# A change to a kernel

A Trainium2 kernel in Tile. Each change is traced through the code before it is run; then its result is given, and at the end why.

## The inputs

From the reference program:

~~~python
D_MODEL = 1024
BATCH = 1
SEQ = 256
DEPTH = 1
HEAD_DIM = 64
N_HEADS_MOBA = 8
N_HEADS_SB = 8
D_MOBA = N_HEADS_MOBA * HEAD_DIM
D_SB = N_HEADS_SB * HEAD_DIM
MOBA_BLOCK = 256
MOBA_TOP_K = 3
Q_CHUNK = 128
ROPE_THETA = 500000.0
ROPE_DIM = HEAD_DIM // 4
D_FF = 2816
FFN_RES = 0.5
EPS = 1e-6
D_IN = 3 * D_MOBA + 3 * D_SB + 2 * D_MODEL
NEG = -1e30
DEPTH_2 = 2
CHUNK = 64
N_MEM = 256
A_GROUPS = 4
A_GROUP_DIM = 128
A_WIDTH = A_GROUPS * A_GROUP_DIM
A_BLOCK = 128
FOX_HEADS = 8
FOX_HEAD_DIM = 64
FOX_WIDTH = FOX_HEADS * FOX_HEAD_DIM
Q_BLOCK = 128
POOL_WINDOWS = (2, 4, 8, 16)
POOL_GROUP_DIM = 128
POOL_WIDTH = len(POOL_WINDOWS) * POOL_GROUP_DIM
CONV_WIDTH = 512
CONV_K = 3
MIX_WIDTH = 1024
EVEN_IN = 2 * A_WIDTH + 3 * FOX_WIDTH + FOX_HEADS
ODD_IN = POOL_WIDTH + 3 * CONV_WIDTH
XA_HEADS = 4
XA_HEAD_DIM = 128
XA_WIDTH = XA_HEADS * XA_HEAD_DIM
D_FF_2 = -(-(8 * D_MODEL) // (3 * 256)) * 256
N_EVEN = (DEPTH_2 + 1) // 2
N_ODD = DEPTH_2 // 2
def setup_inputs(seed=0):
    out = dict(first_inputs(seed))
    for name, value in second_inputs(seed + 1).items():
        if name != "x":
            out[name + "_2"] = value
    return out
def setup_inputs(seed=0):
    import zlib
    import numpy as np
    out = dict(_drawn_inputs(seed))
    spreads = {}
    factors = {'b_gate': 8.0,
     'g_xa_2': 8.0,
     'g_mem_2': 5.558,
     'xa_gq_2': 8.0,
     'xa_gk_2': 8.0,
     'e_g_qn_2': 5.912,
     'e_g_kn_2': 5.207,
     'o_s_pool_2': 2.95}
    for name, (base, spread) in spreads.items():
        noise = np.random.default_rng([zlib.crc32(name.encode()), seed]).standard_normal(out[name].shape)
        drawn = base * np.exp(spread * noise) if base else spread * noise
        out[name] = __import__('jax').numpy.asarray(drawn.astype(out[name].dtype))
    for name, factor in factors.items():
        out[name] = (out[name] * factor).astype(out[name].dtype)
    return out
~~~

## The kernel

This version passes the check below. Parts that the changes do not touch are left out, as marked.

~~~python
import heapq
import math
from contextlib import ExitStack
import numpy as np
import concourse.bass as bass
import concourse.tile as tile
from concourse import mybir
from concourse._compat import with_exitstack
F32 = mybir.dt.float32
F32R = mybir.dt.float32r
I32 = mybir.dt.int32
AF = mybir.ActivationFunctionType
ALU = mybir.AluOpType
AX = mybir.AxisListType
NEG = -(2.0 ** 100)
EPS = 1e-6
NR, NH, NS, NX = 3, 5, 18, 6
OFF, NSPL, OFFM = 100, 4, 50
NWARM, D_HOLD = 16, 4500.0
P_SB, P_MO, P_FX = 5000.0, 5200.0, 2800.0
D_NORM, D_MEM, D_SB1, D_SB2, D_ROPE, D_SM1, D_SM2, D_FIN = 3400.0, 8000.0, 3600.0, 2200.0, 3500.0, 3200.0, 1600.0, 2000.0
D_GV, P_GV = 6500.0, 1500.0
D_CU1, D_N2, D_N1, D_V, D_FF, D_GM2, D_SC, D_GM, P_MEM = 2000.0, 4200.0, 3000.0, 1800.0, 3500.0, 4000.0, 1.0, 8000.0, 1000.0
D_KC, D_QC, D_AUG, D_U1, D_U2, D_CUM = 5000.0, 5500.0, 6000.0, 5000.0, 1400.0, 3000.0
SW = 528
VEC_ROWS = {}
# ... lines 27 to 31 left out
NVEC = _r
C_ID, C_MN, C_MT, C_GE, C_LE, C_ONE, C_FR, NCST = 0, 128, 384, 640, 768, 896, 1024, 1032
C_B0, C_B1, C_BX, NBAND = 0, 512, 1024, 1088
TRACE = None
CUR = ['']
def _constants():
    i = np.arange(128)
    c = np.zeros((128, NCST), np.float32)
    c[:, C_ID:C_ID + 128] = np.eye(128)
    for r in range(2):
        c[:, C_MN + r * 128:C_MN + (r + 1) * 128] = np.where(i[None, :] > i[:, None], NEG, 0.0)
        c[:, C_MT + r * 128:C_MT + (r + 1) * 128] = np.where(i[:, None] >= i[None, :], NEG, 0.0)
    c[:, C_GE:C_GE + 128] = i[:, None] >= i[None, :]
    c[:, C_LE:C_LE + 128] = i[:, None] <= i[None, :]
    c[:, C_ONE:C_ONE + 128] = 1.0
    c[:, C_FR:C_FR + 8] = (np.float32(500000.0) ** (-np.arange(8, dtype=np.float32) * np.float32(2.0) / np.float32(16)))[None]
    return c
def _bands():
    i = np.arange(128)
    c = np.zeros((128, NBAND), np.float32)
    s, t = i[:, None], i[None, :]
    for g, w in enumerate((2, 4, 8, 16)):
        inside = (s <= t) & (s > t - w)
        cnt = np.minimum(t + 1, w)
        c[:, C_B0 + g * 128:C_B0 + (g + 1) * 128] = inside / cnt - (s == t)
        c[:, C_B1 + g * 128:C_B1 + (g + 1) * 128] = inside / float(w) - (s == t)
        tt = np.arange(16)[None, :] + 128
        c[:, C_BX + g * 16:C_BX + (g + 1) * 16] = (s > tt - w) / float(w)
    return c
@with_exitstack
def tile_net(ctx: ExitStack, tc: tile.TileContext, I: dict, out: bass.AP):
    nc = tc.nc
    act, dve, pool, pe = nc.scalar, nc.vector, nc.gpsimd, nc.tensor
    cst = ctx.enter_context(tc.tile_pool(name="cst", bufs=1))
    wrp = ctx.enter_context(tc.tile_pool(name="wr", bufs=NR))
    whp = ctx.enter_context(tc.tile_pool(name="wh", bufs=NH))
    xp = ctx.enter_context(tc.tile_pool(name="xp", bufs=NX))
    slp = ctx.enter_context(tc.tile_pool(name="sl", bufs=NS))
    smp = ctx.enter_context(tc.tile_pool(name="sm", bufs=24))
    psb = ctx.enter_context(tc.tile_pool(name="psb", bufs=5, space=bass.MemoryType.PSUM))
    psz = ctx.enter_context(tc.tile_pool(name="psz", bufs=3, space=bass.MemoryType.PSUM))
    def S(name="s"):
        return slp.tile([128, SW], F32, tag="s", name=name)
    def SR(name="r"):
        t = slp.tile([128, SW], F32, tag="s", name=name)
        return t.bitcast(F32R)[:, 0:512].rearrange("p (a t) -> p a t", a=2)
    def X4(name="x4"):
        return xp.tile([128, 4, 2, 256], F32R, tag="x", name=name)
    def sm(name="m"):
        return smp.tile([128, 16], F32, tag="m", name=name)
    def PS(name="b"):
        return psb.tile([128, 512], F32, tag="b", name=name)
    def PZ(name="z"):
        return psz.tile([128, 512], F32, tag="z", name=name)
    clock, seq, events = [0.0], [0], []
    def at(delay, fn):
        seq[0] += 1
        heapq.heappush(events, (clock[0] + delay, seq[0], fn))
    def fire():
        due, _, fn = heapq.heappop(events)
        clock[0] = max(clock[0], due)
        fn()
    def poll():
        while events and events[0][0] <= clock[0]:
            fire()
    def co(gen, delay=0.0):
        tok = [False]
        def step():
            try:
                d = next(gen)
            except StopIteration:
                tok[0] = True
                return
            at(d, step)
        if delay:
            at(delay, step)
        else:
            step()
        return tok
    def need(*toks):
        for t in toks:
            while not t[0]:
                fire()
    def mm(o, l, r, start=True, stop=True):
        n = 1
        for d in r.shape[1:]:
            n *= d
        clock[0] += n / 2.4 * (1 if n >= 256 and r.dtype == F32R else 4)
        i = pe.matmul(o, l, r, start=start, stop=stop)
        if TRACE is not None:
            import sys as _s
            f = _s._getframe(1)
            TRACE[i.ins.name] = (f.f_code.co_name, f.f_lineno, CUR[0])
    def tbs(tb):
        return slice(tb * 128, tb * 128 + 128)
    ctx.enter_context(tc.manual_schedule(engines={mybir.EngineType.PE}))
    def XF(name="xf"):
        return xp.tile([128, 2048], F32, tag="x", name=name)
    plan = []
    def plan_cols(key, w, cols, kb=8):
        n = 2048 // kb
        for c in cols:
            plan.append((key, w[:, c * n:(c + 1) * n].rearrange("(k p) c -> p k c", p=128), kb))
    def plan_rows(key, w, order=None):
        for r in order or range(w.shape[0] // 256):
            plan.append((key, w[r * 256:(r + 1) * 256, :].rearrange("(k p) c -> p k c", p=128), 2))
    def plan_ffn(key, wg, wu, wd):
        for p in range(11):
            plan_cols(key + "g", wg, [p])
            plan_cols(key + "u", wu, [p])
        plan_rows(key + "d", wd)
    EORDER = [2, 3, 0, 1]
# ... lines 144 to 154 left out
    for l in range(2):
        if l == 0:
# ... lines 157 to 162 left out
            plan_rows("ewout", I["e_w_out_2"][0], EORDER)
        else:
            w = I["o_w_in_2"][0]
            plan_cols("zc", w, [0, 1])
# ... lines 167 to 175 left out
        plan_ffn(f"s{l}", I["w_gate_2"][l], I["w_up_2"][l], I["w_down_2"][l])
    st = {"load": 0, "split": 0, "get": 0, "done": 0}
    raw, split = {}, {}
    def load_next():
        i = st["load"]
        if i >= len(plan):
            return
        st["load"] += 1
        key, ap, kb = plan[i]
        t = wrp.tile([128, 2048], F32, tag="w", name=f"w_{key}{i}")
        d = t.rearrange("p (k c) -> p k c", k=kb)
        if i:
            nc.sync.dma_start(d, ap)
        else:
            nc.sync.dma_start(d[:, 0:4, :], ap[:, 0:4, :])
            nc.sync.dma_start(x[1], xin[1])
            nc.sync.dma_start(d[:, 4:8, :], ap[:, 4:8, :])
        raw[i] = t
    def split_next():
        i = st["split"]
        if i >= len(plan):
            return
        st["split"] += 1
        key, ap, kb = plan[i]
        t = raw.pop(i)
        hl = whp.tile([128, 2, 2048], F32R, tag="h", name=f"h_{key}{i}")
# ... lines 202 to 204 left out
        for c in range(NSPL):
            s = slice(c * (2048 // NSPL), (c + 1) * (2048 // NSPL))
            act.activation(hi[:, s], t[:, s], AF.Copy)
            dve.tensor_sub(lo[:, s], t[:, s], hi[:, s].bitcast(F32))
        tc.cur_priority = p0
        split[i] = (hi.rearrange("p (k c) -> p k c", k=kb), lo.rearrange("p (k c) -> p k c", k=kb))
    def get(key):
        i = st["get"]
        assert plan[i][0] == key, (plan[i][0], key)
        while st["split"] <= i:
            fire()
        st["get"] += 1
        CUR[0] = f"{key}{i}"
        return split.pop(i)
    def done(n=1):
        for _ in range(n):
            st["done"] += 1
            while st["split"] < min(st["done"] + NH, st["load"]):
                split_next()
                load_next()
    def mm_ws(o, W, jj, aT, m=128):
        hi, lo = W
        nk = hi.shape[1]
        cs = slice(jj * m, jj * m + m)
        for k in range(nk):
            xh, xl = aT(k)[:, 0, :], aT(k)[:, 1, :]
            mm(o, hi[:, k, cs], xh, k == 0, False)
            mm(o, hi[:, k, cs], xl, False, False)
            mm(o, lo[:, k, cs], xh, False, k == nk - 1)
            poll()
    def mm_nat(o, W, aT, tb):
        hi, lo = W
        nk = hi.shape[1]
        for k in range(nk):
            xh, xl = aT(k)[:, 0, tbs(tb)], aT(k)[:, 1, tbs(tb)]
            mm(o, xh, hi[:, k, :], k == 0, False)
            mm(o, xh, lo[:, k, :], False, False)
            mm(o, xl, hi[:, k, :], False, k == nk - 1)
            poll()
    def mm_rows(acc, W, kk, a, tb, n, first, last):
        hi, lo = W
        ah, al = a[:, 0, tbs(tb)], a[:, 1, tbs(tb)]
        ns = slice(n * 512, (n + 1) * 512)
        mm(acc, ah, hi[:, kk, ns], first, False)
        mm(acc, ah, lo[:, kk, ns], False, False)
        mm(acc, al, hi[:, kk, ns], False, last)
        poll()
    def nat_skew(key, aT, toks):
        W = [get(key), get(key)]
        bk = [PS("pn"), PS("pn")]
        for tb in range(2):
            need(toks[tb])
            for i in range(2):
                mm_nat(bk[tb][:, i * 256:(i + 1) * 256], W[i], aT, tb)
            if tb == 1:
                done(2)
            yield bk[tb]
    def nat_piece(key, aT):
        W = get(key)
        bk = PS("pn")
        for tb in range(2):
            mm_nat(bk[:, tb * 256:(tb + 1) * 256], W, aT, tb)
        done()
        return bk
    def ws_piece(key, aT):
        W = get(key)
        bk = PS("pw")
        for jj in range(2):
            mm_ws(bk[:, jj * 256:jj * 256 + 256], W, jj, aT)
        done()
        return bk
    def tail(W, aT, accs, started, coef, post, atoks=None):
        n = len(W)
        toks = []
        order = [(h, i) for i in range(n) for h in range(2)] if atoks else [(h, i) for h in range(2) for i in range(n)]
        for tb in range(2):
            for h, i in order:
                if atoks:
                    need(atoks[tb][i])
                for kk in range(2):
                    mm_rows(accs[tb][h], W[i], kk, aT(2 * i + kk), tb, h, not started and i == 0 and kk == 0,
                            i == n - 1 and kk == 1)
                if i == n - 1:
                    s = slice(h * 512, (h + 1) * 512)
                    with tc.high_priority():
                        if coef == 1.0:
                            dve.tensor_add(x[tb][:, s], accs[tb][h], x[tb][:, s])
                        else:
                            dve.scalar_tensor_tensor(x[tb][:, s], accs[tb][h], coef, x[tb][:, s], ALU.mult, ALU.add)
            toks.append(co(post(tb)))
        nxt["tok"] = toks
        if "stt" in nxt:
            a, b = nxt["sqr"], nxt["stt"]
            def held():
                with tc.issue_after(a.ins), tc.issue_after(b.ins):
                    done(n)
            at(D_HOLD, held)
        else:
            done(n)
    def out_proj(key, n, aT, post, atoks=None, mid=()):
        accs = [[PS("acc"), PS("acc")] for _ in range(2)]
        W = [get(key), get(key)]
        if n == 4:
            for tb in range(2):
                for i in range(2):
                    for kk in range(2):
                        for h in range(2):
                            mm_rows(accs[tb][h], W[i], kk, aT(2 * i + kk), tb, h, i == 0 and kk == 0, False)
                    if tb == 1:
                        done()
            need(*mid)
            W = [get(key), get(key)]
            tail(W, lambda k: aT(4 + k), accs, True, 1.0, post)
        else:
            tail(W, aT, accs, False, 1.0, post, atoks)
    x = [cst.tile([128, 1024], F32, name=f"x{tb}") for tb in range(2)]
    xin = I["x"].rearrange("o (b p) d -> (o b) p d", p=128)
    act.preload_act_table_set("silu_and_others")
    ck = cst.tile([128, NCST], F32, name="ck")
    for i in range(2):
        nc.sync.dma_start(x[0][:, i * 512:(i + 1) * 512], xin[0][:, i * 512:(i + 1) * 512])
    nc.sync.dma_start(ck[:, 0:128], I["cst"][:, 0:128])
    def bcast(dst, src, n):
        nc.sync.dma_start(dst, src.rearrange("(o n) -> o n", o=1).broadcast_to([128, n]))
    def gains(src):
        g = [S("g")[:, 0:512], S("g")[:, 0:512]]
        for i in range(2):
            bcast(g[i], src[i * 512:(i + 1) * 512], 512)
        return g
    g1 = gains(I["ffn1_norm"][0])
    for _ in range(NR):
        load_next()
    vec = cst.tile([128, NVEC], F32, name="vec")
    pos_i = cst.tile([128, 2], I32, name="pos_i")
    def late_loads():
        nc.sync.dma_start(ck[:, 128:NCST], I["cst"][:, 128:NCST])
        nc.sync.dma_start(vec, I["vec"])
        nc.gpsimd.dma_start(pos_i, I["positions"].rearrange("o (b p) -> (o p) b", p=128))
    ident = ck[:, C_ID:C_ID + 128]
    cr = cst.tile([128, 640], F32R, name="cr")
    mhalf = cst.tile([128, 16], F32, name="mhalf")
    dve.memset(mhalf, -0.5)
    def col(name, i=0):
        r, c = VEC_ROWS[name]
        return vec[:, r + i:r + i + 1]
    def transposes(t, srcs, rows=128):
        clock[0] += 107.0 * len(srcs)
        for i, a in enumerate(srcs):
            pe.transpose(t[0:rows, i * 128:(i + 1) * 128], a, ident)
    def row_rstd(halves, junk):
        ss, v, r = sm("ss"), sm("v"), sm("rs")
        for i in range(2):
            nxt["sqr"] = act.activation(junk[i], halves[i], AF.Square, accum_out=ss[:, i:i + 1])
        dve.tensor_scalar(v[:, 0:1], ss[:, 0:1], 1.0 / 1024, EPS, ALU.mult, ALU.add)
        dve.scalar_tensor_tensor(v[:, 1:2], ss[:, 1:2], 1.0 / 1024, v[:, 0:1], ALU.mult, ALU.add)
        pool.tensor_tensor(r[:, 0:1], v[:, 1:2], mhalf[:, 0:1], ALU.pow)
        return r[:, 0:1]
    warm = cst.tile([128, 128], F32, name="warm")
    dve.memset(warm, 0.0)
    wps = PZ("warm")
    for _ in range(NWARM):
        pe.matmul(wps[:, 0:128], warm, warm, start=True, stop=True)
    def halves_of(t):
        return [t[:, 0:512], t[:, 512:1024]]
    def split_to(hi, lo, src, scale=None):
        if scale is None:
            act.activation(hi, src, AF.Copy)
            dve.tensor_sub(lo, src, hi.bitcast(F32))
        else:
            act.activation(hi, src, AF.Copy, scale=scale)
            dve.scalar_tensor_tensor(lo, src, scale, hi.bitcast(F32), ALU.mult, ALU.subtract)
    def blocks(t, a=4):
        return t.rearrange("p (k t) -> p k t", k=a)
    def norm_T(src, g, dst, tb, r=None, lat=None):
        xs = [S("xs")[:, 0:512], S("xs")[:, 0:512]]
        with tc.high_priority():
            if r is None:
                r = row_rstd(src, xs)
            for i in range(2):
                nxt["stt"] = dve.scalar_tensor_tensor(xs[i], src[i], r, g[i], ALU.mult, ALU.mult)
        yield lat or D_NORM
        for i in range(2):
            with tc.high_priority():
                t = PZ("t")
                transposes(t, [xs[i][:, tbs(k)] for k in range(4)])
                split_to(dst[i][:, :, 0, tbs(tb)], dst[i][:, :, 1, tbs(tb)], blocks(t))
            yield 100
    def kview(tiles):
        return lambda k: tiles[k // 4][:, k % 4]
    nxt = {}
    def norm_post(src):
        g = gains(src)
        def post(tb):
            if tb == 0:
                nxt["xT"] = [X4("xT"), X4("xT")]
            return norm_T(halves_of(x[tb]), g, nxt["xT"], tb)
        return post
    def ffn(key, coef, mk_post):
        aT = kview(nxt["xT"])
        hx = [X4("hT"), X4("hT")]
        hs = {}
        def hT(j):
            return hx[j // 4][:, j % 4] if j < 8 else hs[j]
        W = [get(key + "g"), get(key + "u")]
        toks, ftok = nxt["tok"], []
        def first(bk, tb):
            a = S("a")
            act.activation(a[:, 0:256], bk[:, 0:256], AF.Silu)
            dve.tensor_tensor(a[:, 256:512], a[:, 0:256], bk[:, 256:512], ALU.mult)
            yield D_FF
            t = PZ("t")
            transposes(t, [a[:, 256:384], a[:, 384:512]])
            split_to(hx[0][:, 0:2, 0, tbs(tb)], hx[0][:, 0:2, 1, tbs(tb)], blocks(t[:, 0:256], 2))
        bks = [PS("gu"), PS("gu")]
        for a, tb in ((0, 0), (0, 1), (1, 0), (1, 1)) if key == "f1" else ((0, 0), (1, 0), (0, 1), (1, 1)):
            need(toks[tb])
            mm_nat(bks[tb][:, a * 256:(a + 1) * 256], W[a], aT, tb)
            if a == 1:
                ftok.append(co(first(bks[tb], tb)))
        done(2)
        for p in range(1, 11):
            W = [get(key + "g"), get(key + "u")]
            for jj in range(2):
                j = 2 * p + jj
                bk = PS("gu")
                for i in range(2):
                    mm_ws(bk[:, i * 256:(i + 1) * 256], W[i], jj, aT)
                a = S("a")
                act.activation(a[:, 0:256], bk[:, 0:256], AF.Silu)
                dve.tensor_tensor(a[:, 256:512], a[:, 0:256], bk[:, 256:512], ALU.mult)
                if j >= 8:
                    hs[j] = SR("hT")
                split_to(hT(j)[:, 0, :], hT(j)[:, 1, :], a[:, 256:512])
            done(2)
        need(*ftok)
        acc = [[PS("acc"), PS("acc")] for _ in range(2)]
        for p in range(8):
            W = get(key + "d")
            for kk in range(2):
                for tb in range(2):
                    for n in range(2):
                        mm_rows(acc[tb][n], W, kk, hT(2 * p + kk), tb, n, p == 0 and kk == 0, False)
            done()
            if p == 4:
                post = mk_post()
        W = [get(key + "d") for _ in range(3)]
        tail(W, lambda k: hT(16 + k), acc, True, coef, post)
    nxt["xT"] = [X4("xT"), X4("xT")]
    nxt["tok"] = [co(norm_T(halves_of(x[0]), g1, nxt["xT"], 0, None, 1.0))]
    h0 = nxt["sqr"], nxt["stt"]
    nxt["tok"].append(co(norm_T(halves_of(x[1]), g1, nxt["xT"], 1, None, D_N1)))
    with tc.issue_after(h0[0].ins), tc.issue_after(h0[1].ins):
        split_next()
    load_next()
    with tc.issue_after(nxt["sqr"].ins), tc.issue_after(nxt["stt"].ins):
        split_next()
    load_next()
    for _ in range(NH - 2):
        split_next()
        load_next()
    at(10000.0, late_loads)
    ffn("f1", 0.5, lambda: norm_post(I["mix_norm"][0]))
    dve.tensor_copy(cr, ck[:, 0:640])
    identR, mnR, mtR = cr[:, 0:128], cr[:, C_MN:C_MN + 256], cr[:, C_MT:C_MT + 256]
    cc = cst.tile([128, 2, 4, 16], F32, name="cc")
    sn = cst.tile([128, 2, 4, 16], F32, name="sn")
    hb = cst.tile([128, 16], F32, name="hb")
    def tables():
        pf = sm("pf")
        dve.tensor_copy(pf[:, 0:2], pos_i)
        c1 = 6.28125
        rest = 2 * math.pi - c1
        c2 = float((np.array([rest], np.float32).view(np.uint32) & np.uint32(0xFFFFF000)).view(np.float32)[0])
        c3 = float(np.float32(rest - c2))
        pi_f = float(np.nextafter(np.float32(math.pi), np.float32(0)))
        for tb in range(2):
            an, kf, r, s2 = sm("an")[:, 0:8], sm("kf")[:, 0:8], sm("r")[:, 0:8], sm("s2")
            dve.tensor_scalar(an, ck[:, C_FR:C_FR + 8], pf[:, tb:tb + 1], None, ALU.mult)
            dve.tensor_scalar(kf, an, 1.0 / (2 * math.pi), None, ALU.mult)
            dve.tensor_scalar(kf, kf, 12582912.0, None, ALU.add)
            dve.tensor_scalar(kf, kf, -12582912.0, None, ALU.add)
            dve.scalar_tensor_tensor(r, kf, -c1, an, ALU.mult, ALU.add)
            dve.scalar_tensor_tensor(r, kf, -c2, r, ALU.mult, ALU.add)
            dve.scalar_tensor_tensor(r, kf, -c3, r, ALU.mult, ALU.add)
            dve.tensor_scalar(r, r, pi_f, -pi_f, ALU.min, ALU.max)
            act.activation(s2[:, 0:8], r, AF.Sin, scale=0.5)
            act.activation(s2[:, 8:16], r, AF.Sin)
            dve.tensor_tensor(s2[:, 0:8], s2[:, 0:8], s2[:, 0:8], ALU.mult)
            for h in range(4):
                for o in (0, 8):
                    dve.tensor_scalar(cc[:, tb, h, o:o + 8], s2[:, 0:8], -2.0, 1.0, ALU.mult, ALU.add)
                    dve.tensor_scalar(sn[:, tb, h, o:o + 8], s2[:, 8:16], 1.0 if o else -1.0, None, ALU.mult)
        r0 = VEC_ROWS["b_gate"][0]
        dve.tensor_scalar(hb, vec[:, r0:r0 + 16], 0.5, None, ALU.mult)
    tables()
    aT = kview(nxt["xT"])
    def to_yT(src, yT, tb):
        t = PZ("t")
        transposes(t, [src[:, tbs(k)] for k in range(4)])
        split_to(yT[:, :, 0, tbs(tb)], yT[:, :, 1, tbs(tb)], blocks(t))
    def after(toks, gen):
        while not all(t[0] for t in toks):
            yield 300.0
        yield from gen
    def pair(t, pr):
        return t[pr // 2][:, (pr % 2) * 256:(pr % 2) * 256 + 256]
    vb = [S("vb"), S("vb")]
    for tb, bk in enumerate(nat_skew("sbv", aT, nxt["tok"])):
        act.activation(vb[tb][:, 0:512], bk, AF.Copy)
    qb, kb_ = [S("qb"), S("qb")], [S("kb"), S("kb")]
    for dst, sc in ((qb, 0.125), (kb_, 1.0)):
        for p in range(2):
            bk = ws_piece("sbqk", aT)
            last = act.activation(dst[p][:, 0:512], bk, AF.Copy, scale=sc)
    def sb_head(h, ob):
        pr, r = h // 2, (h % 2) * 64
        q, k = pair(qb, pr)[r:r + 64], pair(kb_, pr)[r:r + 64]
        z = PZ("z")
        mm(z[:, 0:256], identR, mtR, True, False)
        mm(z[:, 0:128], k[:, 0:128], q[:, 0:128], False, False)
        mm(z[:, 128:256], k[:, 128:256], q[:, 128:256], False, True)
        mm(z[:, 256:384], k[:, 0:128], q[:, 128:256])
        zs, a = S("zs")[:, 0:384], S("a")[:, 0:384]
        act.activation(a, z[:, 0:384], AF.Abs)
        dve.tensor_copy(zs, z[:, 0:384])
        act.activation(a, a, AF.Exp, scale=-1.0)
        act.activation(a, a, AF.Ln, bias=1.0)
        dve.scalar_tensor_tensor(a, zs, 0.0, a, ALU.max, ALU.add)
        yield D_SB1
        c = PZ("c")
        ge, one = ck[:, C_GE:C_GE + 128], ck[:, C_ONE:C_ONE + 128]
        mm(c[:, 0:256], ge, a[:, 0:256])
        mm(c[:, 256:384], ge, a[:, 256:384], True, False)
        mm(c[:, 256:384], one, a[:, 128:256], False, True)
        dve.tensor_sub(zs, zs, c[:, 0:384])
        act.activation(zs, zs, AF.Exp)
        yield D_SB2
        hs = slice(h * 64, h * 64 + 64)
        mm(ob[0][:, hs], zs[:, 0:128], vb[0][:, hs])
        mm(ob[1][:, hs], zs[:, 256:384], vb[0][:, hs], True, False)
        mm(ob[1][:, hs], zs[:, 128:256], vb[1][:, hs], False, True)
    ybT = X4("ybT")
    def sb_finish(ob):
        ys = [S("yn")[:, 0:512] for _ in range(2)]
        for tb in range(2):
            act.activation(ys[tb], ob[tb], AF.Copy)
        yield 1500.0
        for tb in range(2):
            to_yT(ys[tb], ybT, tb)
    with tc.issue_after(last.ins):
        act.preload_act_table_set("natural_log_exp_and_others")
    ob = [PS("ob"), PS("ob")]
    sbt = [co(sb_head(h, ob), 1200.0 + P_SB * h) for h in range(8)]
    sbt.append(co(after(list(sbt), sb_finish(ob))))
    def rope_T(bk, dst):
        qr = S("qr")[:, 0:512]
        act.activation(qr, bk, AF.Copy)
        b3, q3 = bk.rearrange("p (h d) -> p h d", d=64), qr.rearrange("p (h d) -> p h d", d=64)
        t1 = S("rt")
        ta = t1[:, 0:128].rearrange("p (h d) -> p h d", d=16)
        tb_ = t1[:, 128:256].rearrange("p (h d) -> p h d", d=16)
        c_, s_ = cc.rearrange("p b h d -> p (b h) d"), sn.rearrange("p b h d -> p (b h) d")
        dve.tensor_tensor(ta, b3[:, :, 0:16], c_, ALU.mult)
        dve.tensor_tensor(tb_[:, :, 0:8], b3[:, :, 8:16], s_[:, :, 0:8], ALU.mult)
        dve.tensor_tensor(tb_[:, :, 8:16], b3[:, :, 0:8], s_[:, :, 8:16], ALU.mult)
        dve.tensor_add(q3[:, :, 0:16], ta, tb_)
        yield D_ROPE
        t = PZ("t")
        transposes(t, [qr[:, tb * 256 + pr * 128:tb * 256 + pr * 128 + 128] for pr in range(2) for tb in range(2)])
        act.activation(dst[:, 0:512], t, AF.Copy)
    qa, ka = [S("qa"), S("qa")], [S("ka"), S("ka")]
    rtok = []
    for dst in (qa, ka):
        for p in range(2):
            rtok.append(co(rope_T(nat_piece("moba", aT), dst[p])))
    va = [S("va")[:, 0:512].rearrange("p (b c) -> p b c", b=2) for _ in range(2)]
    for p in range(2):
        act.activation(va[p].rearrange("p b c -> p (b c)"), nat_piece("moba", aT), AF.Copy)
    def softmax_head(h, q, k, v, scale, sums, ob):
        z = PZ("z")
        mm(z[:, 0:256], identR, mnR, True, False)
        mm(z[:, 0:128], q[:, 0:128], k[:, 0:128], False, False)
        mm(z[:, 128:256], q[:, 128:256], k[:, 128:256], False, True)
        mm(z[:, 256:384], q[:, 128:256], k[:, 0:128])
        m = sm("mx")
# ... lines 590 to 600 left out
        pt = S("pt")
        act.activation(pt[:, 0:384], t[:, 0:384], AF.Copy)
        yield D_SM2
        hs = slice(h * 64, h * 64 + 64)
        mm(ob[0][:, hs], pt[:, 0:128], v(h, 0))
        mm(ob[1][:, hs], pt[:, 256:384], v(h, 0), True, False)
        mm(ob[1][:, hs], pt[:, 128:256], v(h, 1), False, True)
    def softmax_finish(sums, yT, ob):
        rc = sm("rc")
        dve.reciprocal(rc, sums)
        ys = [S("yn")[:, 0:512] for _ in range(2)]
        for tb in range(2):
            dve.tensor_tensor(ys[tb].rearrange("p (h d) -> p h d", d=64),
                              ob[tb].rearrange("p (h d) -> p h d", d=64),
                              rc[:, tb * 8:tb * 8 + 8].rearrange("p (h o) -> p h o", o=1).to_broadcast([128, 8, 64]),
                              ALU.mult)
        yield D_FIN
        for tb in range(2):
            to_yT(ys[tb], yT, tb)
    yaT = X4("yaT")
    sums = sm("sums")
    ob = [PS("ob"), PS("ob")]
    def moba(h):
        r = (h % 2) * 64
        return softmax_head(h, pair(qa, h // 2)[r:r + 64], pair(ka, h // 2)[r:r + 64],
                            lambda h, tb: va[h // 4][:, tb, (h % 4) * 64:(h % 4) * 64 + 64], 0.125, sums, ob)
    need(*sbt[:8])
    need(*rtok)
    mt = [co(moba(h), 1.0 + P_MO * h) for h in range(8)]
    mt.append(co(after(list(mt), softmax_finish(sums, yaT, ob))))
    gx = [XF("gt"), XF("gt")]
    gt = [gx[p // 4][:, (p % 4) * 512:(p % 4) * 512 + 512] for p in range(8)]
# ... lines 633 to 640 left out
    for c in range(2):
        W = [get("bra"), get("brb")]
        for jj in range(4):
            j = c * 4 + jj
            bk = PS("br")
            mm_ws(bk[:, 0:256], W[0], jj, lambda k: yaT[:, k])
            mm_ws(bk[:, 256:512], W[1], jj, lambda k: ybT[:, k])
            a = S("ma")
            o = (j % 2) * 256
            dve.scalar_tensor_tensor(a[:, 0:256], gt[j // 2][:, o:o + 256], 1.0, bk[:, 0:256], ALU.add, ALU.mult)
            dve.scalar_tensor_tensor(a[:, 256:512], gt[4 + j // 2][:, o:o + 256], 1.0, bk[:, 256:512], ALU.add, ALU.mult)
            dve.tensor_add(a[:, 0:256], a[:, 0:256], a[:, 256:512])
            split_to(mT[c][:, jj, 0, :], mT[c][:, jj, 1, :], a[:, 0:256], 0.5)
        done(2)
    out_proj("wout", 4, kview(mT), norm_post(I["ffn2_norm"][0]))
    def mk_post_first():
        fg = gains(I["final_norm"])
        gm = gains(I["g_mix_2"][0])
        def post(tb):
# ... lines 660 to 665 left out
            with tc.high_priority():
# ... lines 667 to 674 left out
                dve.scalar_tensor_tensor(v[:, 1:2], ss[:, 3:4], 1.0 / 1024, v[:, 4:5], ALU.mult, ALU.add)
                pool.tensor_tensor(r[:, 0:2], v[:, 0:2], mhalf[:, 0:2], ALU.pow)
            gen = norm_T(xg, gm, nxt["xT"], tb, r[:, 1:2], D_N2)
            yield next(gen)
# ... lines 679 to 684 left out
    def mem_T(l):
# ... lines 686 to 688 left out
        for mb in range(2):
            ms = [S("ms")[:, 0:512], S("ms")[:, 0:512]]
            for i in range(2):
                nc.sync.dma_start(ms[i], mr[mb][:, i * 512:(i + 1) * 512])
            msl.append(ms)
        def scale(mb):
            p0 = tc.cur_priority
            tc.cur_priority = p0 + OFFM
            j = S("j")[:, 0:512]
            r = row_rstd(msl[mb], [j, j])
            for i in range(2):
                dve.scalar_tensor_tensor(msl[mb][i], msl[mb][i], r, g[i], ALU.mult, ALU.mult)
            tc.cur_priority = p0
        def turn(mb, dst):
            for i in range(2):
                t = PZ("t")
                transposes(t, [msl[mb][i][:, tbs(k)] for k in range(4)])
                split_to(dst[i][:, :, 0, tbs(mb)], dst[i][:, :, 1, tbs(mb)], blocks(t))
                yield P_MEM
        def go():
            dst = [X4("mT"), X4("mT")]
            nxt["mtok"] = [co(turn(mb, dst), 1.0 + 2 * P_MEM * mb) for mb in range(2)]
            nxt["mT"] = kview(dst)
        return scale, go
    def head_norm(src, dst, nh, hd):
        sq = S("sq")[:, 0:512]
        nxt["sq"] = act.activation(sq, src, AF.Square)
        ss, v, r = sm("ss")[:, 0:nh], sm("v")[:, 0:nh], sm("rs")[:, 0:nh]
        dve.reduce_sum(ss, sq.rearrange("p (h d) -> p h d", d=hd), axis=AX.X)
        dve.tensor_scalar(v, ss, 1.0 / hd, EPS, ALU.mult, ALU.add)
        pool.tensor_tensor(r, v, mhalf[:, 0:nh], ALU.pow)
        dve.tensor_tensor(dst, src.rearrange("p (h d) -> p h d", d=hd),
                          r.rearrange("p (h o) -> p h o", o=1).to_broadcast([128, nh, hd]), ALU.mult)
    def xattn(l, mk_post):
# ... lines 723 to 728 left out
        def k_chain(p, bk):
            n = S("xn")[:, 0:512]
            head_norm(bk, n.rearrange("p (h d) -> p h d", d=128), 4, 128)
            yield D_KC
            t = PZ("t")
            transposes(t, [n[:, (mb * 2 + i) * 128:(mb * 2 + i + 1) * 128] for i in range(2) for mb in range(2)])
            act.activation(kT[p][:, 0:512], t, AF.Copy, scale=gk)
            yield 900.0
        def q_chain(tb, bk):
            n = S("xn")[:, 0:512]
            head_norm(bk, n.rearrange("p (h d) -> p h d", d=128), 4, 128)
            yield D_QC
            t = PZ("t")
            transposes(t, [n[:, tbs(k)] for k in range(4)])
            for i in range(2):
                d3 = blocks(qT[i][:, 0:512], 2)[:, :, tbs(tb)]
                act.activation(d3, blocks(t[:, i * 256:(i + 1) * 256], 2), AF.Copy, scale=gq)
            yield 1000.0
# ... lines 747 to 750 left out
        for tb, bk in enumerate(nat_skew("xq", aT, xtok)):
# ... lines 752 to 797 left out
    def even():
# ... lines 799 to 803 left out
        wfl = wfs[:, 64:128].rearrange("p (k c) -> p k c", c=8)
        split_to(wfh, wfl, wf)
        bsb = S("bsb")[:, 0:512]
        bcast(bsb, I["e_b_s_2"][0].rearrange("g t -> (g t)"), 512)
        ws = S("ws")[:, 0:512].rearrange("p (g t) -> p g t", g=4)
        nc.sync.dma_start(ws, I["wsT"].rearrange("g s t -> s g t"))
        bf = sm("bf")
        for tb in range(2):
# ... lines 812 to 817 left out
        for tb, bk in enumerate(nat_skew("fv", aT, nxt["tok"])):
            last = act.activation(fv[tb][:, 0:512], bk, AF.Copy)
        with tc.issue_after(last.ins):
            act.preload_act_table_set("natural_log_exp_and_others")
# ... lines 822 to 824 left out
        def cums():
            fs = S("fs")[0:8, 0:256]
            act.activation(fs, fb[0:8, 0:256], AF.Copy)
            yield D_CU1
            t = PZ("t")
# ... lines 830 to 838 left out
            cb = PZ("cb")
            le, one = ck[:, C_LE:C_LE + 128], ck[:, C_ONE:C_ONE + 128]
            mm(cb[:, 0:8], le, lf[:, 0:8])
            mm(cb[:, 8:16], le, lf[:, 8:16], True, False)
            mm(cb[:, 8:16], one, lf[:, 0:8], False, True)
            act.activation(cs, cb[:, 0:16], AF.Copy)
        ctok = co(cums())
        qk = [XF("fqT"), XF("fkT")]
        qT, kT = [[t[:, i * 512:(i + 1) * 512] for i in range(4)] for t in qk]
        def aug(p, bk, isq, g, dst):
# ... lines 849 to 853 left out
            if isq:
                pool.memset(a[:, :, 64:65], 1.0)
                dve.tensor_copy(a4[:, :, :, 65], c4)
            else:
                dve.tensor_scalar(a4[:, :, :, 64], c4, -1.0, None, ALU.mult)
                pool.memset(a[:, :, 65:66], 1.0)
            yield D_AUG
            for hh in range(2):
# ... lines 862 to 864 left out
                if hh == 0:
                    act.activation(d, t[0:66, :], AF.Copy, scale=g[0:66])
                else:
                    dve.tensor_scalar(d, t[0:66, :], g[0:66], None, ALU.mult)
                yield 900.0
        atok = []
        for key, isq, g, dst in (("fq", True, gq[:, 0:1], qT), ("fk", False, gk, kT)):
            for p in range(2):
                atok.append(co(aug(p, nat_piece(key, aT), isq, g, dst)))
        sums = sm("sums")
        ybT, yaT = X4("ybT"), X4("yaT")
        ob = [PS("ob"), PS("ob")]
        def fox(h):
            return softmax_head(h, qT[h // 2][0:66, (h % 2) * 256:(h % 2) * 256 + 256],
                                kT[h // 2][0:66, (h % 2) * 256:(h % 2) * 256 + 256],
                                lambda h, tb: fv[tb][:, h * 64:h * 64 + 64], 1.0, sums, ob)
        turn = [0]
        def head(h):
            while not (atok[h // 4][0] and atok[2 + h // 4][0] and turn[0] == h):
                yield 200.0
            def nxt_turn():
                turn[0] = h + 1
            at(P_FX, nxt_turn)
            yield from fox(h)
        pool.memset(ws[64:128, :, 0:64], 0.0)
        scale_mem, go_mem = mem_T(0)
        ft = [co(head(h), 1.0 + h) for h in range(8)]
        ft.append(co(after(list(ft), softmax_finish(sums, ybT, ob))))
        gv, ut = [S("gv")[:, 0:512] for _ in range(2)], [S("ut")[:, 0:512] for _ in range(2)]
        for p in range(2):
            act.activation(gv[p], nat_piece("gv", aT), AF.Copy)
            at(D_SC, lambda p=p: scale_mem(p))
        for p in range(2):
            act.activation(ut[p], ws_piece("gu", aT), AF.Copy)
        need(*ft[:8])
        with tc.issue_after(nxt["exp"].ins):
            for t in gv + ut:
                act.activation(t, t, AF.Gelu_apprx_tanh)
        def gmlp(p):
# ... lines 904 to 911 left out
            for i in range(2):
                g = p * 2 + i
                s = slice(i * 256, i * 256 + 256)
                dve.scalar_tensor_tensor(blocks(t[:, s], 2), blocks(b[:, s], 2), col("e_g_v_2", g),
                                         bsb[:, tbs(g)].rearrange("p (o t) -> p o t", o=1).to_broadcast([128, 2, 128]),
                                         ALU.mult, ALU.add)
            dve.tensor_tensor(t, t, ut[p], ALU.mult)
            split_to(yaT[:, 2 * p:2 * p + 2, 0, :], yaT[:, 2 * p:2 * p + 2, 1, :], blocks(t, 2))
            yield 2500.0
        gtok = [co(gmlp(p)) for p in range(2)]
        need(*ft)
        at(D_GM, go_mem)
        y = kview([ybT, yaT])
        post = norm_post(I["g_xa_2"][0])
        out_proj("ewout", 4, y, post, None, gtok)
    def odd():
        aT = kview(nxt["xT"])
        wp = S("wp")[:, 0:512].rearrange("p (g d) -> p g d", g=4)
        nc.sync.dma_start(wp, I["o_w_pool_2"][0].rearrange("g c d -> c g d"))
        bd = [S("bd")[:, 0:512], S("bd")[:, 0:512], S("bd")[:, 0:64]]
        for t, o, n in zip(bd, (C_B0, C_B1, C_BX), (512, 512, 64)):
            nc.sync.dma_start(t, I["bands"][:, o:o + n])
        zc = [S("zc")[:, 0:512] for _ in range(2)]
        for tb, bk in enumerate(nat_skew("zc", aT, nxt["tok"])):
            act.activation(zc[tb], bk, AF.Copy)
        ycT, ydT = X4("ycT"), X4("ydT")
        def pools(gp):
            yield 1500.0 + 2500.0 * gp
            b = PZ("pl")
            for i in range(2):
# ... lines 942 to 944 left out
                mm(b[:, o:o + 128], zc[0][:, tbs(g)], b0)
                mm(b[:, o + 128:o + 144], zc[1][:, tbs(g)], b1[:, 0:16], True, False)
                mm(b[:, o + 128:o + 144], zc[0][:, tbs(g)], bx, False, True)
                mm(b[:, o + 144:o + 256], zc[1][:, tbs(g)], b1[:, 16:128])
            pt = S("plT")[:, 0:512]
            act.activation(pt, b, AF.Copy)
            yield 1500.0
            b2 = PZ("pl2")
            for i in range(2):
                mm(b2[:, i * 256:i * 256 + 256], wp[:, gp * 2 + i, :], pt[:, i * 256:i * 256 + 256])
            for i in range(2):
                g = gp * 2 + i
                split_to(ycT[:, g, 0, :], ycT[:, g, 1, :], b2[:, i * 256:i * 256 + 256], col("o_s_pool_2", g))
        ptok = [co(pools(gp)) for gp in range(2)]
        hd = [S("hd")[:, 0:512] for _ in range(2)]
        for p in range(2):
            act.activation(hd[p], ws_piece("hd", aT), AF.Copy)
        xg = [S("xg").rearrange("p (a t) -> p a t", a=2) for _ in range(2)]
        cv = [S("cv")[:, 0:512] for _ in range(2)]
        for p in range(2):
            pool.memset(xg[p][:, :, 0:2], 0.0)
            b = ws_piece("gc", aT)
            dve.tensor_tensor(xg[p][:, :, 2:258], blocks(b, 2), blocks(hd[p], 2), ALU.mult)
            for jj in range(2):
                j = 2 * p + jj
                c = cv[p][:, jj * 256:jj * 256 + 256]
                dve.tensor_scalar(c, xg[p][:, jj, 0:256], col("o_conv_w_2", j), None, ALU.mult)
                dve.scalar_tensor_tensor(c, xg[p][:, jj, 1:257], col("o_conv_w_2", 4 + j), c, ALU.mult, ALU.add)
                dve.scalar_tensor_tensor(c, xg[p][:, jj, 2:258], col("o_conv_w_2", 8 + j), c, ALU.mult, ALU.add)
        scale_mem, go_mem = mem_T(1)
        for mb in range(2):
            scale_mem(mb)
        for p in range(2):
            W = get("gb")
            for jj in range(2):
                b = PS("pg")
                mm_ws(b[:, 0:256], W, jj, aT)
                t = S("yd")[:, 0:256]
                dve.tensor_tensor(t, b[:, 0:256], cv[p][:, jj * 256:jj * 256 + 256], ALU.mult)
                split_to(ydT[:, 2 * p + jj, 0, :], ydT[:, 2 * p + jj, 1, :], t)
            done()
        need(*ptok)
        at(D_GM2, go_mem)
        out_proj("owout", 4, kview([ycT, ydT]), norm_post(I["g_xa_2"][1]))
    def last_post(tb):
        nc.sync.dma_start(out.rearrange("o (b p) d -> (o b) p d", p=128)[tb], x[tb])
        yield 1.0
    even()
    xattn(0, lambda: norm_post(I["g_ffn_2"][0]))
    ffn("s0", 1.0, lambda: norm_post(I["g_mix_2"][1]))
    odd()
    xattn(1, lambda: norm_post(I["g_ffn_2"][1]))
    ffn("s1", 1.0, lambda: last_post)
    assert st["get"] == len(plan)
_DIRECT = ["x", "positions", "ffn1_norm", "mix_norm", "ffn2_norm", "g_mix_2", "g_xa_2", "g_mem_2", "g_ffn_2", "ffn1_w_gate", "ffn1_w_up", "ffn1_w_down", "w_in", "w_branch_moba", "w_branch_sb", "w_out",
           "ffn2_w_gate", "ffn2_w_up", "ffn2_w_down", "final_norm", "mem_2", "xa_wq_2", "xa_wkv_2", "xa_wo_2",
           "w_gate_2", "w_up_2", "w_down_2", "e_w_in_2", "e_b_f_2", "e_b_s_2", "e_w_out_2", "o_w_in_2",
           "o_w_pool_2", "o_w_out_2"]
def _arrays(inputs):
    a = {n: np.ascontiguousarray(inputs[n]) for n in _DIRECT}
    rows = []
    for n, (r, c) in VEC_ROWS.items():
        v = np.asarray(inputs[n]).reshape(-1)
        if n in ("e_g_qn_2", "e_g_kn_2"):
            v = np.concatenate([v, np.ones(64, np.float32)])
        rows.append(v.reshape(c, 128))
    a["vec"] = np.ascontiguousarray(np.concatenate(rows).T)
    a["wsT"] = np.ascontiguousarray(np.asarray(inputs["e_w_s_2"])[0].transpose(0, 2, 1))
    a["cst"] = _constants()
    a["bands"] = _bands()
    return a
def kernel(**inputs):
    import concourse.bacc as bacc
    from concourse.bass_utils import run_bass_kernel_spmd
    nc = bacc.Bacc("TRN2", target_bir_lowering=False, num_devices=1)
    arrays = {f"in_{n}_dram": a for n, a in _arrays(inputs).items()}
    I = {n[3:-5]: nc.dram_tensor(n, a.shape, mybir.dt.from_np(a.dtype), kind="ExternalInput").ap()
         for n, a in arrays.items()}
    out = nc.dram_tensor("out_0_dram", (1, 256, 1024), F32, kind="ExternalOutput").ap()
    with tile.TileContext(nc) as tc:
        tile_net(tc, I, out)
    r = run_bass_kernel_spmd(nc, [arrays], core_ids=[0])
    return r.results[0]["out_0_dram"]
~~~

## The check

Each version is built for the chip and then run in the instruction-level simulator with its race detector on. The run must end, and the outputs must be finite and agree with the reference within bounds. A version can fail by a data race, a semaphore race, a deadlock, NaN or inf, wrong values, a read of memory that it has not written, or a refusal by the build. The simulator fills memory that was never written with NaN and refuses most reads of bytes that still belong to an earlier tile. Tile gives a tile its slot at its first write; tiles of one tag take their slots in the order in which the code first writes them, while other ready work may be reordered; a deadlock over slots is found when the kernel is built.

## Change 1, to the kernel above

~~~diff
--- before.py
+++ after.py
@@ -275,6 +275,7 @@
         return bk
     def tail(W, aT, accs, started, coef, post, atoks=None):
         n = len(W)
+        o = out.rearrange("o (b p) d -> (o b) p d", p=128) if st["get"] == len(plan) else None
         toks = []
         order = [(h, i) for i in range(n) for h in range(2)] if atoks else [(h, i) for h in range(2) for i in range(n)]
         for tb in range(2):
@@ -284,7 +285,13 @@
                 for kk in range(2):
                     mm_rows(accs[tb][h], W[i], kk, aT(2 * i + kk), tb, h, not started and i == 0 and kk == 0,
                             i == n - 1 and kk == 1)
-                if i == n - 1:
+                if i == n - 1 and o is not None:
+                    m = 2 if tb and h else 1
+                    for c in range(m):
+                        s = slice(h * 512 + c * (512 // m), h * 512 + (c + 1) * (512 // m))
+                        dve.tensor_add(x[tb][:, s], accs[tb][h][:, s.start - h * 512:s.stop - h * 512], x[tb][:, s])
+                        (nc.scalar if c else nc.sync).dma_start(o[tb][:, s], x[tb][:, s])
+                elif i == n - 1:
                     s = slice(h * 512, (h + 1) * 512)
                     with tc.high_priority():
                         if coef == 1.0:
@@ -341,7 +348,7 @@
         nc.sync.dma_start(vec, I["vec"])
         nc.gpsimd.dma_start(pos_i, I["positions"].rearrange("o (b p) -> (o p) b", p=128))
     ident = ck[:, C_ID:C_ID + 128]
-    cr = cst.tile([128, 640], F32R, name="cr")
+    cr = cst.tile([128, C_FR], F32R, name="cr")
     mhalf = cst.tile([128, 16], F32, name="mhalf")
     dve.memset(mhalf, -0.5)
     def col(name, i=0):
@@ -464,7 +471,8 @@
         load_next()
     at(10000.0, late_loads)
     ffn("f1", 0.5, lambda: norm_post(I["mix_norm"][0]))
-    dve.tensor_copy(cr, ck[:, 0:640])
+    dve.tensor_copy(cr, ck[:, 0:C_FR])
+    geR, oneR = cr[:, C_GE:C_GE + 128], cr[:, C_ONE:C_ONE + 128]
     identR, mnR, mtR = cr[:, 0:128], cr[:, C_MN:C_MN + 256], cr[:, C_MT:C_MT + 256]
     cc = cst.tile([128, 2, 4, 16], F32, name="cc")
     sn = cst.tile([128, 2, 4, 16], F32, name="sn")
@@ -520,37 +528,38 @@
         pr, r = h // 2, (h % 2) * 64
         q, k = pair(qb, pr)[r:r + 64], pair(kb_, pr)[r:r + 64]
         z = PZ("z")
-        mm(z[:, 0:256], identR, mtR, True, False)
+        mm(z[:, 0:512].rearrange("p (a t) -> p a t", t=256)[:, :, 0:128], identR, blocks(mtR, 2), True, False)
         mm(z[:, 0:128], k[:, 0:128], q[:, 0:128], False, False)
-        mm(z[:, 128:256], k[:, 128:256], q[:, 128:256], False, True)
-        mm(z[:, 256:384], k[:, 0:128], q[:, 128:256])
+        mm(z[:, 256:384], k[:, 128:256], q[:, 128:256], False, True)
+        mm(z[:, 128:256], k[:, 0:128], q[:, 128:256])
         zs, a = S("zs")[:, 0:384], S("a")[:, 0:384]
+        ah, al = S("ah").bitcast(F32R)[:, 0:512], S("al").bitcast(F32R)[:, 0:512]
+        for t in (ah, al):
+            pool.memset(t[:, 384:512], 0.0)
         act.activation(a, z[:, 0:384], AF.Abs)
         dve.tensor_copy(zs, z[:, 0:384])
         act.activation(a, a, AF.Exp, scale=-1.0)
         act.activation(a, a, AF.Ln, bias=1.0)
         dve.scalar_tensor_tensor(a, zs, 0.0, a, ALU.max, ALU.add)
+        split_to(ah[:, 0:384], al[:, 0:384], a)
         yield D_SB1
         c = PZ("c")
-        ge, one = ck[:, C_GE:C_GE + 128], ck[:, C_ONE:C_ONE + 128]
-        mm(c[:, 0:256], ge, a[:, 0:256])
-        mm(c[:, 256:384], ge, a[:, 256:384], True, False)
-        mm(c[:, 256:384], one, a[:, 128:256], False, True)
+        mm(c[:, 0:384], geR, ah[:, 0:384], True, False)
+        mm(c[:, 0:384], geR, al[:, 0:384], False, False)
+        mm(c[:, 128:384], oneR, ah[:, 256:512], False, False)
+        mm(c[:, 128:384], oneR, al[:, 256:512], False, True)
         dve.tensor_sub(zs, zs, c[:, 0:384])
         act.activation(zs, zs, AF.Exp)
         yield D_SB2
         hs = slice(h * 64, h * 64 + 64)
-        mm(ob[0][:, hs], zs[:, 0:128], vb[0][:, hs])
-        mm(ob[1][:, hs], zs[:, 256:384], vb[0][:, hs], True, False)
-        mm(ob[1][:, hs], zs[:, 128:256], vb[1][:, hs], False, True)
+        o = pair(ob, pr)[r:r + 64]
+        mm(o, vb[0][:, hs], zs[:, 0:256], True, False)
+        mm(o[:, 128:256], vb[1][:, hs], zs[:, 256:384], False, True)
     ybT = X4("ybT")
     def sb_finish(ob):
-        ys = [S("yn")[:, 0:512] for _ in range(2)]
-        for tb in range(2):
-            act.activation(ys[tb], ob[tb], AF.Copy)
-        yield 1500.0
-        for tb in range(2):
-            to_yT(ys[tb], ybT, tb)
+        for i in range(2):
+            split_to(ybT[:, 2 * i:2 * i + 2, 0, :], ybT[:, 2 * i:2 * i + 2, 1, :], blocks(ob[i], 2))
+        yield 1.0
     with tc.issue_after(last.ins):
         act.preload_act_table_set("natural_log_exp_and_others")
     ob = [PS("ob"), PS("ob")]
@@ -987,7 +996,6 @@
         at(D_GM2, go_mem)
         out_proj("owout", 4, kview([ycT, ydT]), norm_post(I["g_xa_2"][1]))
     def last_post(tb):
-        nc.sync.dma_start(out.rearrange("o (b p) d -> (o b) p d", p=128)[tb], x[tb])
         yield 1.0
     even()
     xattn(0, lambda: norm_post(I["g_ffn_2"][0]))
~~~

### Trace

**Step 1. Hunks in order.**
- `tail`: new `o`, a view of `out`, set only when `st["get"] == len(plan)`. The last evacuation splits by `m`, then DMAs from `nc.sync` or `nc.scalar`.
- `cr`: from `[128, 640]` to `[128, C_FR]` F32R, in pool `cst`.
- The `cr` copy widens; `geR` and `oneR` are new.
- `sb_head`: new z column order, tiles `ah`, `al` (tag "s"), two memsets, F32R cumulative matmuls, and a transposed output in `ob`.
- `sb_finish`: splits `ob` straight into `ybT`, without `yn` tiles or transposes.
- `last_post`: its output DMA is removed.

**Step 2. Is `o` set in exactly one call of `tail`?** `ffn` takes its last three pieces with `W = [get(key + "d") for _ in range(3)]` before calling `tail`. `st["get"]` reaches `len(plan)` only in `ffn("s1", ...)`, as the closing assert demands. Earlier calls have later pieces ungot, so `o` is None and they keep the old branch. The coefficient of s1 is 1.0, so `tensor_add` is the right operation.

**Step 3. Does every output element leave?** With tb=0, h=0: m=1, s=0:512, accumulator columns 0:512. With tb=0, h=1: s=512:1024, accumulator columns 0:512. With tb=1, h=1: m=2, s=512:768 then 768:1024, accumulator columns 0:256 and 256:512. The DMAs tile each row of `out` once. Each reads what the preceding add wrote to `x[tb][:, s]`, a dependency Tile tracks. SP and ACT may both issue plain DMAs. `last_post` remains a generator because of `yield 1.0`, so `co` works.

**Step 4. Do the wider constants exist in time?** `late_loads` fills `ck[:, 128:NCST]`, and `C_FR` = 1024 lies inside it. The copy follows the first FFN, whose simulated clock far passes 10000. C_GE = 768:896 and C_ONE = 896:1024 are now inside `cr`. Their values are 0 and 1, exact in F32R.

**Step 5. The mask and z.** `z[:, 0:512]` viewed as [128,2,256] and cut to 0:128 gives columns 0:128 and 256:384, and `blocks(mtR, 2)` is [128,2,128]. The shapes agree. The next two matmuls add k0·q0 and k1·q1 there. The last matmul writes k0·q1 to 128:256 with start. It clears the bank's bits, but by the Trainium skill's PSUM page only bits are cleared, not data, and the masked group has already finished. All 384 columns are written before ACT reads them.

**Step 6. The cumulative sums.** `ah` and `al` columns 0:384 come from `split_to`, columns 384:512 from the memsets, so the read `ah[:, 256:512]` is of written bytes. c[0:128] gets ge·a0; c[128:256] gets ge·a(k0,q1) plus one·a(k1,q1); c[256:384] gets ge·a(k1,q1) plus zero. Those are the old sums in the new order. Only the first matmul has start, and later ones add on its columns. The hi and lo halves keep the precision. Whether a Pool memset may name an F32R output is not settled by the Trainium skill; the SBUF side is accessible to GpSimd.

**Step 7. The head output.** For h=0, `o` is `ob[0][0:64, 0:256]`; h=1 uses partitions 64:128; h=2 uses columns 256:512; h=7 is `ob[1][64:128, 256:512]`. The operands `vb[0][:, hs]` [128,64] and `zs[:, 0:256]` give [64,256]. The second matmul adds v1·(k1,q1) on columns 128:256. Could the start of h=2 break h=0's group? They share a bank and quadrants, but each pair is issued back to back, with no `poll()` in `mm`, so h=0's group is closed. Data survives the clear.

**Step 8. `sb_finish`.** Row (h%2)*64+d of pair pr is channel pr*128+row, which is k = pr of `ybT`. `blocks(ob[i], 2)` is [128,2,256], matching `ybT[:, 2 * i:2 * i + 2, 0, :]`. The transposition is no longer needed, and `after` waits for all eight heads.

**Step 9. Could tag "s" run out of slots?** Held tiles are vb, qb, kb (6) and later qa, ka, va (6). A new head takes zs, a, ah, al (4) while the previous one, 5000 after its start, still holds zs until 5800. That is 17 of 18. During the rope pieces va is unwritten: 6+4+5 plus qr and rt is again 17. No forced cycle is visible.

**Step 10. Does SBUF still have space?** The growth is small in isolation, 384·4 = 1536 bytes per partition, but the total is close to the limit, so it is added up.
- wr: 3·8192 = 24576. wh: 5·16384 = 81920. xp: 6·8192 = 49152.
- sl: 18·528·4 = 38016. sm: 24·64 = 1536. Subtotal 195200.
- cst: x 8192, ck 4128, cr 4096, mhalf 64, warm 512, cc 512, sn 512, hb 64, pos_i 8 padded to 32. Subtotal 18112, without `vec`.

The sum is 213312 bytes plus `vec`. The Trainium skill's SBUF page gives 224 KiB active less 16 KiB descriptor scratch, about 208 KiB. The new total exceeds it by a few hundred bytes before `vec` is counted.

**Step 11. Does this agree with the version that passes?** There `cr` was 2560, so the total was 211776 plus `vec`. That leaves about 1,200 bytes, or about 300 columns, for `vec`. `NVEC` is left out, but the visible vectors (b_gate 16 columns, conv 12, a few more) need far fewer, so the passing total fits 208 KiB. The spare room is below the 1536 bytes added, whatever `NVEC` is. No printed line of the change shrinks a pool: NR, NH, NS, NX and SW stay, and removing the `yn` allocations does not change the 18 slots of tag "s". The page says "≈208", so an allocator with slightly more room is the remaining doubt.

**Step 12. Weighing.** The arithmetic, masks, accumulation groups and output DMAs hold up. The F32R memset is an open but weaker doubt, also of the build kind. The space overrun is met on every schedule, when the build places the pools. The forecast is a refusal for lack of SBUF space, caused by `cr = cst.tile([128, C_FR], F32R, name="cr")`.

Verdict before the run: the build refuses it (chance of passing: 23 in 100).

### Result

The version was refused by the build.

~~~text
AssertionError: memset: ap has dtype dt.float32r, which MEMSET cannot write (the compiler back end fails NEFF generation with NCC_IXCG864, an ISA check); memset a float32 bitcast of the access pattern instead, ap.bitcast(dt.float32), which fills it with the constant's float32 bits (a float32r matmul truncates the low 12 mantissa bits of whatever the tile holds)
  line 96, in poll: fire()
  line 93, in fire: fn()
  line 101, in step: d = next(gen)
  line 538, in sb_head: pool.memset(t[:, 384:512], 0.0)
~~~

## Trying a fix

The message says that MEMSET cannot write `dt.float32r`, and it names `pool.memset(t[:, 384:512], 0.0)` in `sb_head`. Step 6 left this open as a doubt and did not decide it. The change makes `ah` and `al` with `S(...).bitcast(F32R)`, so the slice in the loop `for t in (ah, al)` carries that dtype; the first pass already stops the build. The memset is needed, because both `oneR` matmuls read columns 256:512 while `split_to` writes only 0:384. A repair can put zeros in columns 384:512 through a float32 view of the same bytes and keep the F32R view for the matmuls. Casting only inside the memset call does this for both tiles. The other printed memsets passed before the change and are not touched by it.

~~~diff
--- before.py
+++ after.py
@@ -536,5 +536,5 @@
         ah, al = S("ah").bitcast(F32R)[:, 0:512], S("al").bitcast(F32R)[:, 0:512]
         for t in (ah, al):
-            pool.memset(t[:, 384:512], 0.0)
+            pool.memset(t[:, 384:512].bitcast(F32), 0.0)
         act.activation(a, z[:, 0:384], AF.Abs)
         dve.tensor_copy(zs, z[:, 0:384])
~~~

The cast leaves address and element count alone, and float32 zero has the same bits as F32R zero, so the padding stays exact and the refusal should go. No tile or slot is added. The stop came while `sb_head` was being traced, so it may have hidden a later refusal: step 10's count of SBUF space with the 1536 bytes added to `cr`, or a slot deadlock in tag "s". The space count is the main risk, yet a pass remains more likely. Chance of passing: 74 in 100.

The patched version was refused by the build.

~~~text
ValueError: Not enough space for pool "sm" with 1.5 kb per partition, max_allocated=0 in MemoryType.SB. There was 0.84375 kb per partition left
  Pool allocated at kernel.py:70
  line 1033, in kernel: tile_net(tc, I, out)
~~~

### A second try, on top of the first

The first try cured the memset: that refusal is gone, and a second one that it hid now shows, foreseen in steps 10 and 12. Pool "sm" asks for 24 · 64 = 1536 bytes per partition (1.5 kb) and finds 0.84375 kb, or 864 bytes, so 672 are missing. `cr = cst.tile([128, C_FR], F32R, name="cr")` sets it off, growing `cr` by 384 · 4 = 1536 bytes. A repair has to free 672 bytes and keep `geR` and `oneR`. The new width takes in the `C_LE` block, which no printed line reads from `cr`; placing it behind `C_ONE` leaves it out and saves 512. The separate `warm` tile holds another 512 for zeros needed only before `cr` is filled, so it can lie in `cr`. Together that frees 1024 without cutting any pool's slots.

~~~diff
--- before.py
+++ after.py
@@ -31,5 +31,5 @@
     _r += _c
 NVEC = _r
-C_ID, C_MN, C_MT, C_GE, C_LE, C_ONE, C_FR, NCST = 0, 128, 384, 640, 768, 896, 1024, 1032
+C_ID, C_MN, C_MT, C_GE, C_ONE, C_LE, C_FR, NCST = 0, 128, 384, 640, 768, 896, 1024, 1032
 C_B0, C_B1, C_BX, NBAND = 0, 512, 1024, 1088
 TRACE = None
@@ -349,5 +349,5 @@
         nc.gpsimd.dma_start(pos_i, I["positions"].rearrange("o (b p) -> (o p) b", p=128))
     ident = ck[:, C_ID:C_ID + 128]
-    cr = cst.tile([128, C_FR], F32R, name="cr")
+    cr = cst.tile([128, C_LE], F32R, name="cr")
     mhalf = cst.tile([128, 16], F32, name="mhalf")
     dve.memset(mhalf, -0.5)
@@ -367,5 +367,5 @@
         pool.tensor_tensor(r[:, 0:1], v[:, 1:2], mhalf[:, 0:1], ALU.pow)
         return r[:, 0:1]
-    warm = cst.tile([128, 128], F32, name="warm")
+    warm = cr.bitcast(F32)[:, 0:128]
     dve.memset(warm, 0.0)
     wps = PZ("warm")
@@ -472,5 +472,5 @@
     at(10000.0, late_loads)
     ffn("f1", 0.5, lambda: norm_post(I["mix_norm"][0]))
-    dve.tensor_copy(cr, ck[:, 0:C_FR])
+    dve.tensor_copy(cr, ck[:, 0:C_LE])
     geR, oneR = cr[:, C_GE:C_GE + 128], cr[:, C_ONE:C_ONE + 128]
     identR, mnR, mtR = cr[:, 0:128], cr[:, C_MN:C_MN + 256], cr[:, C_MT:C_MT + 256]
~~~

`cst` shrinks by 1024 bytes against 672 missing, so "sm" should fit with 352 to spare. Every printed use of the constants goes by name, and `_constants` fills them by name, so the swap stays consistent. The warm matmuls read zeros in `cr` as float32, and the later copy waits for them. What remains is a hidden slot deadlock in tag "s", where step 9 counts 17 of 18, or a wrong value in the new head layout; both look less likely than a pass. Chance of passing: 80 in 100.

The patched version passed the check.

The run confirms that both refusals are gone and that values, races and slots pass the check; the patched version was not run on a chip. The patch cures both faults for the check. It gives up only the float32r copy of the `C_LE` block and the tile of its own for `warm`, so the copy into `cr` now also waits for the warm matmuls. Each saving alone gives 512 of the 672 bytes, and neither was run alone. Not every printed use of the constants goes by name, as the second try says: `ck[:, 0:128]` and `cr[:, 0:128]` reach the identity block by number, but the swap does not move that block. The left-out lines were not read for uses of the moved blocks or of `cr`; for them only the passing run speaks.

## Why change 1 failed

Two rules decide the case, both enforced by the build. The first comes from the message: a memset's access pattern may not carry float32r, whatever bytes lie beneath. Under a float32 view the bits of 0.0 are all zero, so the truncation of mantissa bits that the message mentions changes nothing.

The second is that the pools of SBUF share one space per partition, so a pool placed late is refused when an earlier one has grown past the room left. The refusal therefore names "sm", although the growth is in `cst`.

Before the change there was no `ah` or `al`, and the `SR` float32r tiles are filled by `split_to`. The narrower `cr` needed 1536 bytes fewer, so "sm" fitted with 864 bytes to spare.

On a chip. The build refuses this version, so no program exists and nothing reaches a chip.

The trace in hindsight. The outcome was right, but the fault that stopped the build first was another. Step 6 touched the real line ("Whether a Pool memset may name an F32R output is not settled") and left it open. Step 12 is false where it calls this "an open but weaker doubt"; the first message names the memset. Its "lack of SBUF space" was real as the second fault: with the memset cured, the build refused pool "sm". Step 11's conclusion that the spare room lies below the 1536 bytes added is borne out: 864 bytes were spare before the change. The limit printed as "≈208 KiB" and the left-out `NVEC` made that sum uncertain until the run. Step 4 is false where it gives `C_GE` as 768:896: in change 1 it is 640:768, and 768:896 is the `C_LE` block. Its conclusion that both constants lie inside the wider `cr` holds all the same.

To carry over. When a change adds a memset to a tile that is declared float32r or viewed through `bitcast(F32R)`, check the dtype of the access pattern that the memset names. The builder refuses float32r there, while a float32 bitcast of the same bytes is accepted. When the same change also widens a tile, add up the pools too, since the first refusal can hide one for lack of space.
